# Shared feed-forward weight units: two of the weight differences move from the Vector engine to ScalarE negation plus an accumulating DMA from the GpSimd queue, with the first-stage activation sums shifted by one item

A Trainium2 kernel in raw Bass, reviewed for correctness before it was run.

## The reference

~~~python
import jax, jax.numpy as jnp
from jax import lax
import numpy as np
D_MODEL = 2048
BATCH = 1
SEQ = 256
DEPTH = 1
CHUNK = 64
Q_BLOCK = 128
PLE_DIM = 256
FOX_HEADS = 8
FOX_HEAD_DIM = D_MODEL // 16
GLA_HEADS = 4
GLA_KEY_DIM = D_MODEL // 16
GLA_VAL_DIM = D_MODEL // 8
GLA_GATE_RANK = 16
GLA_GATE_TAU = 16.0
D_FF = ((8 * D_MODEL // 3 + 255) // 256) * 256
EPS = 1e-6
FOX_W = FOX_HEADS * FOX_HEAD_DIM
GLA_KW = GLA_HEADS * GLA_KEY_DIM
GLA_VW = GLA_HEADS * GLA_VAL_DIM
IN_SPLITS = (FOX_W, FOX_W, FOX_W, FOX_HEADS, GLA_KW, GLA_KW, GLA_VW, GLA_VW, GLA_GATE_RANK)
D_IN = sum(IN_SPLITS)
kernel_name = "hybrid_fox_gla_macaron_ple"
def rms_norm(x, g):
    xf = x.astype(jnp.float32)
    y = xf * lax.rsqrt(jnp.mean(xf * xf, axis=-1, keepdims=True) + EPS)
    return (y * g.astype(jnp.float32)).astype(x.dtype)
def swiglu(x, w_gate, w_up, w_down):
    return (jax.nn.silu(x @ w_gate) * (x @ w_up)) @ w_down
def split_cols(t, sizes):
    out, start = [], 0
    for s in sizes:
        out.append(t[..., start:start + s])
        start += s
    return out
def forgetting_attention(q, k, v, log_f):
    b, s, h, d = q.shape
    nb = s // Q_BLOCK
    f_cum = jnp.cumsum(log_f.astype(jnp.float32), axis=1).transpose(0, 2, 1)
    q_blocks = q.reshape(b, nb, Q_BLOCK, h, d).transpose(1, 0, 2, 3, 4)
    fq_blocks = f_cum.reshape(b, h, nb, Q_BLOCK).transpose(2, 0, 1, 3)
    key_pos = jnp.arange(s)
    scale = d ** -0.5
    def block(args):
        q_i, fq_i, i = args
        logits = jnp.einsum('bqhd,bkhd->bhqk', q_i, k).astype(jnp.float32) * scale
        logits = logits + fq_i[..., :, None] - f_cum[:, :, None, :]
        q_pos = i * Q_BLOCK + jnp.arange(Q_BLOCK)
        causal = key_pos[None, :] <= q_pos[:, None]
        logits = jnp.where(causal, logits, -jnp.inf)
        probs = jax.nn.softmax(logits, axis=-1).astype(v.dtype)
        return jnp.einsum('bhqk,bkhd->bqhd', probs, v)
    out = lax.map(block, (q_blocks, fq_blocks, jnp.arange(nb)))
    return out.transpose(1, 0, 2, 3, 4).reshape(b, s, h * d)
def gla_chunk_causal(q, k, v, log_a):
    b, s, h, dk = q.shape
    dv = v.shape[-1]
    nc = s // CHUNK
    def chunks(t):
        return t.astype(jnp.float32).reshape(b, nc, CHUNK, h, t.shape[-1]).transpose(1, 0, 2, 3, 4)
    qc, kc, vc, ac = chunks(q), chunks(k), chunks(v), chunks(log_a)
    a_cum = jnp.cumsum(ac, axis=2)
    a_tot = a_cum[:, :, -1]
    k_dec = kc * jnp.exp(a_tot[:, :, None] - a_cum)
    qc = qc * (dk ** -0.5)
    def step(state, inp):
        q_c, k_c, v_c, a_c = inp
        state = jnp.exp(a_c)[..., None] * state + jnp.einsum('bchk,bchv->bhkv', k_c, v_c)
        o = jnp.einsum('bchk,bhkv->bchv', q_c, state)
        return state, o
    state0 = jnp.zeros((b, h, dk, dv), jnp.float32)
    _, o = lax.scan(step, state0, (qc, k_dec, vc, a_tot))
    return o.transpose(1, 0, 2, 3, 4).reshape(b, s, h, dv)
def setup_inputs(seed: int = 0) -> dict:
    key = jax.random.key(seed)
    ks = iter(jax.random.split(key, 32))
    f32 = jnp.float32
    def w(shape, fan_in):
        return jax.random.normal(next(ks), (DEPTH,) + shape, f32) * (fan_in ** -0.5)
    def gain(shape):
        return 1.0 + 0.05 * jax.random.normal(next(ks), shape, f32)
    def bias(shape, mean=0.0, std=0.01):
        return mean + std * jax.random.normal(next(ks), shape, f32)
    return {
        "x": jax.random.normal(next(ks), (BATCH, SEQ, D_MODEL), f32),
        "p": jax.random.normal(next(ks), (DEPTH, BATCH, SEQ, PLE_DIM), f32),
        "ffn1_norm": gain((DEPTH, D_MODEL)),
        "ffn1_w_gate": w((D_MODEL, D_FF), D_MODEL),
        "ffn1_w_up": w((D_MODEL, D_FF), D_MODEL),
        "ffn1_w_down": w((D_FF, D_MODEL), D_FF),
        "mix_norm": gain((DEPTH, D_MODEL)),
        "w_in": w((D_MODEL, D_IN), D_MODEL),
        "fox_forget_bias": bias((DEPTH, FOX_HEADS), mean=3.0, std=0.1),
        "gla_gate_up": w((GLA_GATE_RANK, GLA_KW), GLA_GATE_RANK),
        "gla_gate_bias": bias((DEPTH, GLA_KW)),
        "gla_head_norm": gain((DEPTH, GLA_VAL_DIM)),
        "w_branch_fox": w((FOX_W, D_MODEL), FOX_W),
        "w_branch_gla": w((GLA_VW, D_MODEL), GLA_VW),
        "w_merge_gate": w((D_MODEL, 2 * D_MODEL), D_MODEL),
        "b_merge_gate": bias((DEPTH, 2 * D_MODEL)),
        "w_out": w((D_MODEL, D_MODEL), D_MODEL),
        "ffn2_norm": gain((DEPTH, D_MODEL)),
        "ffn2_w_gate": w((D_MODEL, D_FF), D_MODEL),
        "ffn2_w_up": w((D_MODEL, D_FF), D_MODEL),
        "ffn2_w_down": w((D_FF, D_MODEL), D_FF),
        "ple_norm": gain((DEPTH, D_MODEL)),
        "w_ple_proj": w((PLE_DIM, D_MODEL), PLE_DIM),
        "w_ple_gate": w((D_MODEL, D_MODEL), D_MODEL),
        "final_norm": gain((D_MODEL,)),
    }
def reference(x, p, ffn1_norm, ffn1_w_gate, ffn1_w_up, ffn1_w_down, mix_norm, w_in,
              fox_forget_bias, gla_gate_up, gla_gate_bias, gla_head_norm,
              w_branch_fox, w_branch_gla, w_merge_gate, b_merge_gate, w_out,
              ffn2_norm, ffn2_w_gate, ffn2_w_up, ffn2_w_down,
              ple_norm, w_ple_proj, w_ple_gate, final_norm):
    b, s, _ = x.shape
    h = x
    for i in range(DEPTH):
        h = h + 0.5 * swiglu(rms_norm(h, ffn1_norm[i]), ffn1_w_gate[i], ffn1_w_up[i], ffn1_w_down[i])
        u = rms_norm(h, mix_norm[i])
        (fq, fk, fv, f_logit, gq, gk, gv, gr, g_down) = split_cols(u @ w_in[i], IN_SPLITS)
        log_f = jax.nn.log_sigmoid((f_logit + fox_forget_bias[i]).astype(jnp.float32))
        y_fox = forgetting_attention(
            fq.reshape(b, s, FOX_HEADS, FOX_HEAD_DIM),
            fk.reshape(b, s, FOX_HEADS, FOX_HEAD_DIM),
            fv.reshape(b, s, FOX_HEADS, FOX_HEAD_DIM),
            log_f.astype(x.dtype))
        log_a = jax.nn.log_sigmoid((g_down @ gla_gate_up[i] + gla_gate_bias[i]).astype(jnp.float32)) / GLA_GATE_TAU
        o_gla = gla_chunk_causal(
            gq.reshape(b, s, GLA_HEADS, GLA_KEY_DIM),
            gk.reshape(b, s, GLA_HEADS, GLA_KEY_DIM),
            gv.reshape(b, s, GLA_HEADS, GLA_VAL_DIM),
            log_a.reshape(b, s, GLA_HEADS, GLA_KEY_DIM))
        o_gla = rms_norm(o_gla, gla_head_norm[i]).reshape(b, s, GLA_VW).astype(x.dtype)
        y_gla = o_gla * jax.nn.silu(gr)
        gates = jax.nn.sigmoid(u @ w_merge_gate[i] + b_merge_gate[i])
        g_fox, g_gla = gates[..., :D_MODEL], gates[..., D_MODEL:]
        merged = g_fox * (y_fox @ w_branch_fox[i]) + g_gla * (y_gla @ w_branch_gla[i])
        h = h + merged @ w_out[i]
        h = h + 0.5 * swiglu(rms_norm(h, ffn2_norm[i]), ffn2_w_gate[i], ffn2_w_up[i], ffn2_w_down[i])
        ple_gate = jax.nn.sigmoid(rms_norm(h, ple_norm[i]) @ w_ple_gate[i])
        h = h + ple_gate * (p[i].astype(h.dtype) @ w_ple_proj[i])
    return rms_norm(h, final_norm)
_drawn_inputs = setup_inputs
def setup_inputs(seed=0):
    import zlib
    import numpy as np
    out = dict(_drawn_inputs(seed))
    spreads = {}
    factors = {'fox_forget_bias': 43.144,
     'gla_gate_bias': 8.0,
     'gla_head_norm': 4.05,
     'b_merge_gate': 8.0,
     'ffn2_norm': 3.282,
     'ple_norm': 143.998}
    for name, (base, spread) in spreads.items():
        noise = np.random.default_rng([zlib.crc32(name.encode()), seed]).standard_normal(out[name].shape)
        drawn = base * np.exp(spread * noise) if base else spread * noise
        out[name] = __import__('jax').numpy.asarray(drawn.astype(out[name].dtype))
    for name, factor in factors.items():
        out[name] = (out[name] * factor).astype(out[name].dtype)
    return out
~~~

## The kernel before

This version passed the check below.

Parts that the change does not touch are left out, as marked.

~~~python
from collections import namedtuple
from contextlib import ExitStack
import numpy as np
import concourse.bass as bass
from concourse import mybir
P = 128
F32 = mybir.dt.float32
F32R = mybir.dt.float32r
ALU = mybir.AluOpType
ACT = mybir.ActivationFunctionType
AX_X = mybir.AxisListType.X
TOK = 256
TT = TOK // P
D = 2048
KD = D // P
FF = 5632
PARTS = (4, 4, 3)
PLE = 256
HEADS = 8
DH = 128
GH = 4
DK = 128
DV = 256
RANK = 16
TAU = 16.0
CHUNK = 64
EPS = 1e-6
COLS = 512
BK = 2
RING = 4
NEG = -3.0e38
FQ, FK, FV, GQ, GK, GV, GR = 0, 8, 16, 24, 28, 32, 40
SLABS = 48
FLOG = 3 * HEADS * DH
GLA0 = FLOG + HEADS
GDOWN = GLA0 + 2 * GH * DK + 2 * GH * DV
THIN = HEADS + RANK
THIN_FOX = 32
FIRST_BLOCKS = 16
UNITS = KD // BK
US, HS = 3, 2
QUADS = 4
TALL = 5
HID = 16
NEXT_OF = {"ffn1": "project", "ffn2": "ple"}
FIRST = {"ffn1": 1, "ffn2": 0}
# ... lines 47 to 55 left out
PAIR = ffn_pairs()
PAIRS = len(PAIR)
LAST_UP = [i for i in range(PAIRS - 1) if PAIR[i].kind == "up" and PAIR[i + 1].kind == "down"]
# ... lines 59 to 83 left out
PHASES = {
# ... lines 85 to 87 left out
PLE_GROUPS = (("E", 0, 0, "acc0"), ("E", 1, 1, "fox"), ("G", 0, 2, "acc2"), ("E", 2, 10, "fox"),
              ("G", 1, 11, "acc0"), ("E", 3, 19, "fox"), ("G", 2, 20, "acc2"), ("G", 3, 28, "acc0"))
TURNS = {"x": 8, "up1": 22, "down1": 8, "branch": 8, "out": 8, "up2": 22, "p": 1, "down2": 8}
# ... lines 91 to 151 left out
def build(nc, x, x_turned, all_gains, p, ffn1_up, ffn1_w_down, w_in,
# ... lines 153 to 155 left out
    BLOCK, GROUP, TURN, END = starts()
    STAGES, AFTER = item_tables(BLOCK)
# ... lines 158 to 166 left out
    ADDED = {}
# ... lines 168 to 171 left out
    ROWS = {"down1": GROUP["ffn1"] + 2 * (PAIRS - 2), "out": GROUP["out"], "down2": GROUP["ffn2"] + 2 * (PAIRS - 2)}
    UP_TURN = {"ffn1": TURN["up1"], "ffn2": TURN["up2"]}
# ... lines 174 to 181 left out
    with ExitStack() as ctx:
        def sb(name, shape, dt=F32):
            return ctx.enter_context(nc.sbuf_tensor(name, shape, dt))
        def shared(*views):
            size, made = 0, []
            for name, shape, dt in views:
                with nc.sbuf_tensor(name, shape, dt) as made_one:
# ... lines 189 to 195 left out
        def sem(name):
            return ctx.enter_context(nc.semaphore(name))
# ... lines 198 to 240 left out
        def hi_quad(name, q):
            return tiles_in(w_hi)[:, 4 * q:4 * q + 4, :] if q < 2 else more(name)[1][:, 4 * q - 4:4 * q, :]
        def tall(name, q, split):
            if q < 2:
                return tiles_in((raw, raw_r)[split])[:, 4 * q:4 * q + 4, :]
# ... lines 246 to 271 left out
        thin_w = y_r[:, 0:8, :].rearrange("p a (b c) -> p (a b) c", c=P)
        gate_up = gates[0:RANK + 1, 5, 0, :]
        down_t = gates[0:32, 5, 1, 0:TOK]
        embedding = ple_room[:, 0:4, :, :]
        final_gain = ple_room[:, 4:6, :, :].rearrange("p g t c -> p (g t c)")
        p_tm = slab[:, 12:14, :, :].rearrange("p a b c -> p (a b c)").rearrange("p (t c) -> p t c", t=TT)
        p_hi, p_lo = slab_r[:, 14:16, :], slab_r[:, 28:30, :]
        acc = [ctx.enter_context(nc.psum_tensor(f"acc{i}", [P, COLS], F32)) for i in range(4)]
        turn_bank = [ctx.enter_context(nc.psum_tensor(f"turn{i}", [P, COLS], F32)) for i in range(2)]
        fox_bank = [ctx.enter_context(nc.psum_tensor(f"fox{i}", [P, COLS], F32)) for i in range(2)]
        x_banks, y_banks = acc, [*turn_bank, *fox_bank]
        def banks_of(name, pair):
            return x_banks if pair % 2 == 0 else y_banks
        tall_full = [sem(f"tall_full{i}") for i in range(TALL)]
        trio_full = [sem(f"trio_full{i}") for i in range(US)]
        steps_made, parts_copied, combined = sem("steps_made"), sem("parts_copied"), sem("combined")
        half_done = sem("half_done")
        sums_made, sums_hi, sums_lo = sem("sums_made"), sem("sums_hi"), sem("sums_lo")
        raw_full = [sem(f"raw_full{i}") for i in range(RING)]
        hi_split = sem("hi_split")
        lo_split = sem("lo_split")
        multiplied = sem("multiplied")
        read_out = sem("read_out")
        turned = sem("turned")
        turned_hi = sem("turned_hi")
        turned_lo = sem("turned_lo")
        x_full = [sem(f"x_full{i}") for i in range(4)]
        x_t_full = [sem(f"x_t_full{i}") for i in range(RING + 1)]
        gains_full = sem("gains_full")
        first_raw, first_hi, first_lo = sem("first_raw"), sem("first_hi"), sem("first_lo")
        warm_ready = sem("warm_ready")
# ... lines 303 to 320 left out
        fox_max, fox_exp, fox_probs, fox_probs_turned = (sem(n) for n in ("fox_max", "fox_exp", "fox_probs", "fox_probs_turned"))
        fox_probs_t, fox_mixed, fox_y_hi, fox_y_lo = (sem(n) for n in ("fox_probs_t", "fox_mixed", "fox_y_hi", "fox_y_lo"))
        gla_q_turned, gla_q_ready, gla_kv, gla_state = (sem(n) for n in ("gla_q_turned", "gla_q_ready", "gla_kv", "gla_state"))
        gla_read, gla_squares, gla_means, gla_rstds = (sem(n) for n in ("gla_read", "gla_squares", "gla_means", "gla_rstds"))
        gla_y, gla_y_turned, gla_y_hi, gla_y_lo = (sem(n) for n in ("gla_y", "gla_y_turned", "gla_y_hi", "gla_y_lo"))
        tail_full = sem("tail_full")
        embedded = sem("embedded")
        gained = sem("gained")
        last_gate = sem("last_gate")
        final_rows, final_squares = sem("final_rows"), sem("final_squares")
        final_means, final_rstds = sem("final_means"), sem("final_rstds")
        out_ready_act, out_ready_dve, stored = sem("out_ready_act"), sem("out_ready_dve"), sem("stored")
        ple_banks = {"acc0": acc[0:2], "acc2": acc[2:4], "fox": fox_bank}
        def chunk_rows(c):
            return slice((c % 2) * CHUNK, (c % 2) * CHUNK + CHUNK), c // 2
        block = ctx.enter_context(nc.Block())
        @block.sync
        def _(sp):
            def slot_free(blk):
                first = blk - blk % RING
                if first in AFTER:
                    sp.wait_ge(multiplied, AFTER[first][0][blk % RING // 2])
                else:
                    sp.wait_ge(lo_split, blk - RING + 1)
            def load(blk, src):
                if blk >= RING:
                    slot_free(blk)
                sp.dma_start(raw[:, blk % RING, :, :], src.rearrange("(k p) c -> p k c", p=P))\
                  .then_inc(raw_full[blk % RING], 32)
            def feed_forward(name, w_up, w_down):
                if name == "ffn1":
                    sp.dma_start(raw[:, 0, 0, :], w_up[0, 0, :, 0, :]).then_inc(first_raw, 16)
                    sp.dma_start(raw[:, 0, 1, :], w_up[0, 0, :, 2, :]).then_inc(raw_full[0], 32)
                    for j in range(1, FIRST_BLOCKS):
                        if j >= RING:
# ... lines 356 to 363 left out
                        if 5 <= j < 9:
                            columns = slice(COLS * (j - 5), COLS * (j - 4))
                            sp.dma_start(h[:, :, columns], x_tm[:, :, columns]).then_inc(x_full[j - 5], 16)
                for stage in STAGES[name]:
                    for it in stage:
# ... lines 369 to 387 left out
                        if it.kind == "S":
                            sp.dma_start(to, source).then_inc(tall_full[it.raw], 16)
                        if it.kind == "A":
                            sp.dma_start(to[:, 0:3:2, :], first).then_inc(tall_full[it.raw], 16)
                            if it.trio_free > 0:
                                sp.wait_ge(multiplied, it.trio_free)
# ... lines 394 to 418 left out
            for t in range(TT):
                for n in range(2):
                    for ready, c in ((out_ready_act, n), (out_ready_dve, 2 + n)):
                        sp.wait_ge(ready, 2 * t + n + 1)
                        columns = slice(COLS * c, COLS * (c + 1))
                        sp.dma_start(out_tm[:, t, columns], h[:, t, columns]).then_inc(stored, 16)
            sp.wait_ge(stored, 16 * 4 * TT)
        @block.gpsimd
        def _(pool):
            def select(ap, pattern, base, channel, fill, op=ALU.is_ge):
                nc.gpsimd.affine_select(out=ap, in_=ap, pattern=pattern, compare_op=op, fill=fill,
                                        base=base, channel_multiplier=channel).then_inc(pool_chain, 1)
            def root(n):
                pool.wait_ge(meansq_done, n + 1)
                nc.gpsimd.tensor_tensor(rstd[:], meansq[:], minus_half[:], ALU.pow).then_inc(rstd_done, 1)
            nc.gpsimd.memset(ident[:], 0.0).then_inc(pool_chain, 1)
            pool.wait_ge(pool_chain, 1)
            select(ident[:], [[-1, P]], 0, 1, 1.0, ALU.not_equal)
            pool.wait_ge(pool_chain, 2)
            nc.gpsimd.memset(minus_half[:], -0.5).then_inc(ident_ready, 1)
            root(0)
            pool.wait_ge(multiplied, BLOCK["project"])
            nc.gpsimd.memset(ones[:], 1.0).then_inc(pool_chain, 1)
            nc.gpsimd.memset(up_to[:], 1.0).then_inc(pool_chain, 1)
            nc.gpsimd.memset(later_in_chunk[:], 1.0).then_inc(pool_chain, 1)
            nc.gpsimd.memset(causal[:], 0.0).then_inc(pool_chain, 1)
            nc.gpsimd.memset(in_chunk[:], 1.0).then_inc(pool_chain, 1)
            pool.wait_ge(pool_chain, 7)
            select(up_to[:], [[1, P]], 0, -1, 0.0)
            select(later_in_chunk[:], [[-1, P]], -1, 1, 0.0)
            select(causal[:, 0:P], [[-1, P]], 0, 1, NEG)
            select(causal[:, 2 * P:3 * P], [[-1, P]], 0, 1, NEG)
            select(in_chunk[:, 0:1], [[0, 1]], CHUNK - 1, -1, 0.0)
            select(in_chunk[:, 1:2], [[0, 1]], -CHUNK, 1, 0.0)
            pool.wait_ge(pool_chain, 13)
            nc.gpsimd.affine_select(out=later_in_chunk[:, 0:CHUNK], in_=later_in_chunk[:, 0:CHUNK], pattern=[[0, CHUNK]],
                                    compare_op=ALU.is_ge, fill=0.0, base=CHUNK - 1, channel_multiplier=-1).then_inc(consts, 1)
            nc.gpsimd.memset(down_t, 1.0).then_inc(pool_chain, 1)
            nc.gpsimd.memset(y_r[:, 0:8, :].bitcast(F32), 0.0).then_inc(thin_zeroed, 1)
            pool.wait_ge(pool_chain, 14)
            pool.dma_start(forget_bias[:], fox_forget_bias[0:1, :].to_broadcast([P, HEADS])).then_inc(thin_full, 16)
            pool.dma_start(thin_raw[:, :, 0:HEADS],
                           w_in[0, :, FLOG:FLOG + HEADS].rearrange("(k p) c -> p k c", p=P)).then_inc(thin_full, 16)
            pool.dma_start(thin_raw[:, :, HEADS:THIN],
                           w_in[0, :, GDOWN:GDOWN + RANK].rearrange("(k p) c -> p k c", p=P)).then_inc(thin_full, 16)
            pool.dma_start(gate_up[0:RANK, :], gla_gate_up[0]).then_inc(thin_full, 16)
            pool.dma_start(gate_up[RANK:RANK + 1, :], gla_gate_bias[0:1, :]).then_inc(thin_full, 16)
            def load_bias(g):
                if g >= 2:
                    pool.wait_ge(read_out, GROUP["merge"] + g - 1)
                pool.dma_start(merge_bias[:, g % 2, :],
                               b_merge_gate[0:1, COLS * g:COLS * (g + 1)].to_broadcast([P, COLS]))\
                    .then_inc(bias_full[g % 2], 16)
            def load_behind(head):
                if head >= 2:
                    pool.wait_ge(fox_biased, head - 1)
                pool.dma_start(behind_row[:, head % 2, :], cum_rows[head:head + 1, :].to_broadcast([P, TOK]))\
                    .then_inc(behind_full[head % 2], 16)
            def bias_scores(head):
                pool.wait_ge(behind_full[head % 2], 16 * (head // 2 + 1))
                if head >= 2:
                    pool.wait_ge(fox_max, head - 1)
                row, to = behind_row[:, head % 2, :], fox_bias[:, head % 2, :]
                nc.gpsimd.tensor_tensor(to[:, 0:P], causal[:, 0:P], row[:, 0:P], ALU.add)
                nc.gpsimd.tensor_tensor(to[:, P:3 * P], causal[:, P:3 * P], row[:, :], ALU.add).then_inc(fox_biased, 1)
            root(1)
            load_bias(0)
            load_bias(1)
            pool.wait_ge(cum_copied, 1)
            pool.dma_start(cum_rows, thin_rows[0:HEADS, :]).then_inc(cum_stored, 16)
            pool.wait_ge(cum_stored, 16)
            load_behind(0)
            load_behind(1)
            bias_scores(0)
            load_behind(2)
            bias_scores(1)
            load_behind(3)
            for g in range(1, 8):
                if g % 2 == 0:
                    pool.wait_ge(gla_means, g // 2)
                    nc.gpsimd.tensor_tensor(gla_rstd[:], gla_meansq[:], minus_half[:], ALU.pow).then_inc(gla_rstds, 1)
                if g + 1 < 8:
                    load_bias(g + 1)
                    bias_scores(g + 1)
                if g + 3 < 8:
                    load_behind(g + 3)
            pool.wait_ge(gla_means, 4)
            nc.gpsimd.tensor_tensor(gla_rstd[:], gla_meansq[:], minus_half[:], ALU.pow).then_inc(gla_rstds, 1)
            root(2)
            last_part = next(i for i, pair in enumerate(PAIR) if pair.part == len(PARTS) - 1)
            pool.wait_ge(multiplied, STAGES["ffn2"][last_part][0].at)
            pool.dma_start(p_tm, p[0, 0].rearrange("(t p) c -> p t c", p=P)).then_inc(tail_full, 16)
            pool.wait_ge(multiplied, BLOCK["ple"])
            pool.dma_start(final_gain, final_norm.rearrange("(a d) -> a d", a=1).to_broadcast([P, D])).then_inc(tail_full, 16)
            root(3)
            for t in range(TT):
                pool.wait_ge(final_means, t + 1)
                nc.gpsimd.tensor_tensor(rstd[:, t:t + 1], meansq[:, t:t + 1], minus_half[:, t:t + 1], ALU.pow)\
                    .then_inc(final_rstds, 1)
        @block.scalar
        def _(act):
            chain = [0]
            def after_own(ins):
                chain[0] += 1
                ins.then_inc(act_chain, 1)
                act.wait_ge(act_chain, chain[0])
            def split(blk, slot, full):
                act.wait_ge(raw_full[slot], 32 * full)
                if not isinstance(blk, int) or blk >= RING:
                    act.wait_ge(multiplied, split_after(blk) if isinstance(blk, int) else blk - RING + 1)
                nc.scalar.activation(w_hi[:, slot, :, :], raw[:, slot, :, :], ACT.Copy).then_inc(hi_split, 1)
            def splits(blk, j0, j1, full=None):
                for j in range(j0, j1):
                    if full is None:
                        split(blk + j, (blk + j) % RING, filled(blk + j))
                    else:
                        split(blk + j, j % RING, full + j // RING)
            def turn_gained(t, hi, kt, gain):
                act.wait_ge(turned, t + 1 - TURNS["x"])
                for k in range(2):
# ... lines 539 to 553 left out
            def silu(after, name, pair):
                act.wait_ge(multiplied, after)
                banks = banks_of(name, pair)
                if UP_TURN[name] + 2 * PAIR[pair].n > TURNS["x"]:
                    act.wait_ge(turned, UP_TURN[name] + 2 * PAIR[pair].n - TURNS["x"])
                for ct in range(2):
                    for t in range(TT):
                        last = nc.scalar.activation(scratch[:, t, ct * TOK:(ct + 1) * TOK], banks[2 * ct + t][:, 0:TOK], ACT.Silu,
                                                    scale=rstd[:, t:t + 1])
                    last.then_inc(silu_done, 1)
            def split_item(name, it):
                if it.kind == "S":
                    act.wait_ge(tall_full[it.raw], 16 * it.raw_count)
                if it.kind == "A":
                    act.wait_ge(steps_made, it.step)
                act.wait_ge(multiplied, it.quad_free)
                at = 0
                for of in raw_parts(name, it):
                    n = of.shape[1]
                    last = nc.scalar.activation(hi_quad(name, it.quad)[:, at:at + n, :], of, ACT.Copy)
                    at += n
                last.then_inc(hi_split, item_counts(name, it))
            def copy_parts(name, pair):
                last_shared = [it for it in STAGES[name][pair - 1 - FIRST[name]] if it.kind == "A"][-1]
                act.wait_ge(multiplied, last_shared.at + 1)
                if split_sums_so_far[0] > 0:
                    act.wait_ge(sums_lo, split_sums_so_far[0])
                banks = banks_of(name, pair)
                if ADDED[name, pair] > 1:
                    act.wait_ge(combined, ADDED[name, pair] - 1)
                nc.scalar.activation(m1_copy, banks[0][:, :], ACT.Copy)
                nc.scalar.activation(m5_copy, banks[2][:, :], ACT.Copy).then_inc(parts_copied, 1)
            split_sums_so_far = [0]
            def split_sums(name, pair, u):
                n = sum_number(name, pair, u)
                act.wait_ge(sums_made, n + 1)
                nc.scalar.activation(sums_of(pair, u)[0], m1_copy.rearrange("p (s c) -> p s c", s=4), ACT.Copy).then_inc(sums_hi, 1)
                split_sums_so_far[0] = n + 1
            def turn_hidden(name, pair):
                for ct in range(2):
                    t = UP_TURN[name] + 2 * PAIR[pair].n + ct
                    act.wait_ge(turned, t + 1 - TURNS["x"])
                    kt, bank = PAIR[pair].kt0 + 2 * ct, banks_of(name, pair)[2 * ct][:, :].rearrange("p (k c) -> p k c", k=2)
                    if kt < BK * HS:
                        nc.scalar.activation(hid_full[:, kt // BK, :, :], bank, ACT.Copy)
                    nc.scalar.activation(slab_r[:, kt:kt + 2, :], bank, ACT.Copy).then_inc(turned_hi, 1)
            def feed_forward(name, normed, hi, gain, rows=None, p_turn=False):
                for n, stage in enumerate(STAGES[name]):
                    i = FIRST[name] + n
                    for k, it in enumerate(stage):
                        split_item(name, it)
                        if k == 0 and shared_units(name, i):
                            copy_parts(name, i)
                        if k == 1 and i > 0 and PAIR[i - 1].kind == "up":
                            if i == 1:
                                act.wait_ge(rstd_done, normed)
                            silu(stage[0].at, name, i - 1)
                        if k == 1 and n == 0 and rows:
                            rows()
                        if n == 0 and 2 <= k <= 4:
                            split_sums(name, i + 1, k - 2)
                        if k == turned_at(stage) and i > 0 and PAIR[i - 1].kind == "up":
                            turn_hidden(name, i - 1)
                        if i + 1 in LAST_UP and k == sum_made_at(i) + 1:
                            split_sums(name, i + 2, 0)
                        if i in LAST_UP and k == 3:
                            split_sums(name, i + 1, 1)
                        if i == PAIRS - 1 and k == 3:
                            if p_turn:
                                turn_plain(TURN["p"], TURN["p"] % 2, p_hi)
                            turn_rows("down" + name[-1], 0, hi, gain)
                        if i == PAIRS - 1 and k == 5:
                            turn_rows("down" + name[-1], 1, hi, gain)
            def turn_rows(name, c, hi, gain):
                act.wait_ge(read_out, ROWS[name] + c + 1)
                act.wait_ge(sumsq_done, 4 * {"down1": 1, "out": 2, "down2": 3}[name] + c)
# ... lines 630 to 642 left out
            act.wait_ge(first_raw, 16)
            nc.scalar.activation(w_hi[:, 0, 0, :], raw[:, 0, 0, :], ACT.Copy).then_inc(first_hi, 1)
            act.wait_ge(gains_full, 16)
            act.wait_ge(x_t_full[0], 16)
            x_part(0).then_inc(first_hi, 1)
            act.wait_ge(raw_full[0], 32)
            nc.scalar.activation(w_hi[:, 0, 1, :], raw[:, 0, 1, :], ACT.Copy).then_inc(hi_split, 1)
            x_part(1)
            for j in range(1, 8):
# ... lines 652 to 664 left out
            b, g0 = BLOCK["project"], GROUP["project"]
            def project_out(after, bank, slab0, func=ACT.Copy):
                act.wait_ge(multiplied, after)
                for t in range(TT):
# ... lines 669 to 689 left out
            nc.scalar.activation(thin_w[:, :, 0:RANK], thin_raw[:, :, HEADS:THIN], ACT.Copy)
            nc.scalar.activation(thin_w[:, :, THIN_FOX:THIN_FOX + HEADS], thin_raw[:, :, 0:HEADS], ACT.Copy).then_inc(thin_hi_done, 1)
            with act.Fori(3, 4) as i:
                two_groups(i)
# ... lines 694 to 697 left out
            act.wait_ge(thin_mult, 1)
            nc.scalar.activation(thin_rows[:], fox_bank[0][:, 0:TOK], ACT.Copy).then_inc(thin_copied, 1)
            splits(start, 6, 8)
            start += 8
# ... lines 702 to 708 left out
            act.wait_ge(cum_mult, 1)
            nc.scalar.activation(thin_rows[0:HEADS, :], fox_bank[0][0:HEADS, 0:TOK], ACT.Copy, scale=-1.0).then_inc(cum_copied, 1)
            act.wait_ge(decay_mult, 1)
            for t in range(TT):
# ... lines 713 to 721 left out
            for t in range(TT):
                nc.scalar.activation(scratch[:, t, :], fox_bank[t][:, :], ACT.Exp, scale=1.0 / TAU)
            nc.scalar.activation(decay[:], turn_bank[0][:, 0:4 * GH], ACT.Exp, scale=1.0 / TAU).then_inc(suffix_exp, 1)
            splits(start, 7, 8)
            def fox_qk_copy(head):
                act.wait_ge(fox_turned, head + 1)
                nc.scalar.activation(qk_t[:, 0:TOK], fox_bank[0][:, 0:TOK], ACT.Copy, scale=DH ** -0.5)
                nc.scalar.activation(qk_t[:, TOK:], fox_bank[0][:, TOK:], ACT.Copy).then_inc(fox_qk, 1)
            def fox_exponentials(head):
                act.wait_ge(fox_max, head + 1)
# ... lines 732 to 823 left out
            def ple_gate(c):
# ... lines 825 to 828 left out
                for t in range(TT):
                    nc.scalar.activation(scratch[:, t, :], ple_banks[banks][t][:, :], ACT.Sigmoid,
                                         scale=rstd[:, t:t + 1]).then_inc(sigmoid_done, 1)
            def ple_embedding(c):
                _, _, first, banks = next(x for x in PLE_GROUPS if x[:2] == ("E", c))
# ... lines 834 to 872 left out
            for t in range(TT):
                act.wait_ge(last_gate, t + 1)
                nc.scalar.activation(scratch[:, t, :], ple_banks[PLE_GROUPS[-1][3]][t][:, :], ACT.Sigmoid,
                                     scale=rstd[:, t:t + 1]).then_inc(sigmoid_done, 1)
                act.wait_ge(final_rows, t + 1)
                nc.scalar.activation(turn_bank[t][:, :], h[:, t, 3 * COLS:], ACT.Square,
# ... lines 879 to 881 left out
                for c in (0, 1):
                    nc.scalar.activation(h[:, t, COLS * c:COLS * (c + 1)], embedding[:, c, t, :], ACT.Copy,
                                         scale=rstd[:, t:t + 1]).then_inc(out_ready_act, 1)
        @block.vector
        def _(dve):
            chain = [0]
            def after_own(ins):
                chain[0] += 1
                ins.then_inc(dve_chain, 1)
                dve.wait_ge(dve_chain, chain[0])
            def split(blk, slot):
                dve.wait_ge(hi_split, blk + 1)
                nc.vector.tensor_tensor(w_lo[:, slot, :, :], raw[:, slot, :, :], w_hi[:, slot, :, :].bitcast(F32),
                                        ALU.subtract).then_inc(lo_split, 1)
            def splits(blk, j0, j1, slot0=None):
                for j in range(j0, j1):
                    split(blk + j, (blk + j) % RING if slot0 is None else (slot0 + j) % RING)
            def turn_gained(t, hi, lo, kt, gain):
                dve.wait_ge(turned_hi, t + 1)
                for k in range(2):
# ... lines 902 to 906 left out
            def turn_plain(t, bank, hi_ap, lo_ap):
                dve.wait_ge(turned_hi, t + 1)
                nc.vector.tensor_tensor(lo_ap, turn_bank[bank][:, :].rearrange("p (k c) -> p k c", k=2),
                                        hi_ap.bitcast(F32), ALU.subtract).then_inc(turned_lo, 1)
            def mean_square(n):
                dve.wait_ge(sumsq_done, 4 * n + 4)
                after_own(nc.vector.tensor_reduce(meansq[:], sumsq[:], AX_X, ALU.add))
                nc.vector.tensor_scalar(meansq[:], meansq[:], 1.0 / D, EPS, ALU.mult, ALU.add).then_inc(meansq_done, 1)
            silus = [0]
            def hidden_out(name, pair):
# ... lines 917 to 925 left out
            def turn_hidden(name, pair):
                for ct in range(2):
                    t, kt = UP_TURN[name] + 2 * PAIR[pair].n + ct, PAIR[pair].kt0 + 2 * ct
                    dve.wait_ge(turned_hi, t + 1)
                    nc.vector.tensor_tensor(slab_r[:, HID + kt:HID + kt + 2, :],
                                            banks_of(name, pair)[2 * ct][:, :].rearrange("p (k c) -> p k c", k=2),
                                            slab_r[:, kt:kt + 2, :].bitcast(F32), ALU.subtract).then_inc(turned_lo, 1)
            def split_item(name, it):
                dve.wait_ge(hi_split, it.at + 1)
                at = 0
                for of, to in zip(raw_parts(name, it), lo_parts(name, it)):
                    n = of.shape[1]
                    last = nc.vector.tensor_tensor(to, of, hi_quad(name, it.quad)[:, at:at + n, :].bitcast(F32), ALU.subtract)
                    at += n
                last.then_inc(lo_split, item_counts(name, it))
            def make_steps(name, it):
                dve.wait_ge(tall_full[it.raw], 16 * it.raw_count)
                dve.wait_ge(trio_full[it.trio], 16 * it.trio_count)
                q, later = tall(name, it.raw, 0), later_tiles(name, it.trio, 0)
                w21, w22 = later[0][:, 0, :], later[0][:, 1, :]
                t4 = later[0][:, 2, :] if len(later) == 1 else later[1][:, 0, :]
                after_own(nc.vector.tensor_tensor(q[:, 1, :], q[:, 2, :], q[:, 0, :], ALU.subtract))
                nc.vector.tensor_tensor(q[:, 2, :], w22, q[:, 2, :], ALU.subtract)
                after_own(nc.vector.tensor_tensor(q[:, 3, :], w22, q[:, 1, :], ALU.subtract))
                nc.vector.tensor_tensor(t4, w21, q[:, 3, :], ALU.subtract).then_inc(steps_made, 1)
            last_added = [0]
            def combine(name, pair):
                last_added[0] = ADDED[name, pair]
                dve.wait_ge(parts_copied, ADDED[name, pair])
                c11, c21, c12, c22 = banks_of(name, pair)
                after_own(nc.vector.tensor_tensor(m1_copy, c22[:, :], m1_copy, ALU.add))
                nc.vector.tensor_tensor(c12[:, :], c12[:, :], m1_copy, ALU.add)
                after_own(nc.vector.tensor_tensor(c21[:, :], c21[:, :], m1_copy, ALU.add))
                nc.vector.tensor_tensor(c22[:, :], c21[:, :], m5_copy, ALU.add).then_inc(combined, 1)
            def make_sums(name, pair, u, hi=None, lo=None):
                if last_added[0] > 0:
                    dve.wait_ge(combined, last_added[0])
                if PAIR[pair].kind == "down":
# ... lines 964 to 974 left out
                after_own(nc.vector.tensor_tensor(to[:, 1, :], to[:, 0, :], a11, ALU.subtract))
                nc.vector.tensor_tensor(to[:, 3, :], a12, to[:, 1, :], ALU.subtract).then_inc(sums_made, 1)
                dve.wait_ge(sums_made, sum_number(name, pair, u) + 1)
            def split_sums(name, pair, u):
                n = sum_number(name, pair, u)
                dve.wait_ge(sums_hi, n + 1)
                to_hi, to_lo = sums_of(pair, u)
                nc.vector.tensor_tensor(to_lo, m1_copy.rearrange("p (s c) -> p s c", s=4), to_hi.bitcast(F32),
                                        ALU.subtract).then_inc(sums_lo, 1)
                dve.wait_ge(sums_lo, n + 1)
            def add_rows(c, banks, factor):
# ... lines 986 to 990 left out
            def rows_out(c, after, factor):
                dve.wait_ge(multiplied, after)
                add_rows(c, acc[2 * (c % 2):2 * (c % 2) + 2], factor)
            def turn_rows(name, c, hi, lo, gain):
                for k in range(2):
                    turn_gained(TURN[name] + 2 * c + k, hi, lo, 4 * c + 2 * k, gain)
            def feed_forward(name, hi, lo, next_hi, next_lo, gain, first_rows=None, later_rows=None, p_turn=False):
                for n, stage in enumerate(STAGES[name]):
                    i = FIRST[name] + n
                    for k, it in enumerate(stage):
                        if k + 1 < len(stage) and stage[k + 1].kind == "A":
                            make_steps(name, stage[k + 1])
                        split_item(name, it)
                        if k == 0 and n == 0 and first_rows:
                            first_rows()
                        if k == 0 and shared_units(name, i):
                            combine(name, i)
                        if k == 1 and i > 0 and PAIR[i - 1].kind == "up":
                            hidden_out(name, i - 1)
                        if k == 1 and i > 0 and PAIR[i - 1].kind == "down":
                            dve.wait_ge(multiplied, stage[0].at)
                            for ct in range(2):
                                add_rows(2 * PAIR[i - 1].n + ct, banks_of(name, i - 1)[2 * ct:2 * ct + 2], 0.5)
                        if k == 1 and n == 0 and later_rows:
                            later_rows()
                        if n == 0 and 2 <= k <= 4:
                            split_sums(name, i + 1, k - 2)
                        if n == 0 and 1 <= k <= 3:
                            make_sums(name, i + 1, k - 1, hi, lo)
                        if k == turned_at(stage) and i > 0 and PAIR[i - 1].kind == "up":
                            turn_hidden(name, i - 1)
                        if i + 1 in LAST_UP and k == sum_made_at(i):
                            make_sums(name, i + 2, 0)
                        if i + 1 in LAST_UP and k == sum_made_at(i) + 1:
                            split_sums(name, i + 2, 0)
                        if i in LAST_UP and k == 2:
                            make_sums(name, i + 1, 1)
                        if i in LAST_UP and k == 3:
                            split_sums(name, i + 1, 1)
                        if i == PAIRS - 1 and k == 3:
                            if p_turn:
                                turn_plain(TURN["p"], TURN["p"] % 2, p_hi, p_lo)
                            turn_rows("down" + name[-1], 0, next_hi, next_lo, gain)
                        if i == PAIRS - 1 and k == 5:
                            turn_rows("down" + name[-1], 1, next_hi, next_lo, gain)
                dve.wait_ge(half_done, 1 if name == "ffn1" else 2)
                add_rows(2, banks_of(name, PAIRS - 1)[0:2], 0.5)
            def x_part(kt):
# ... lines 1039 to 1075 left out
            nc.vector.tensor_tensor(thin_w[:, :, fox_lo], thin_raw[:, :, 0:HEADS], thin_w[:, :, fox_columns].bitcast(F32),
                                    ALU.subtract).then_inc(thin_lo_done, 1)
            with dve.Fori(7, 10) as i:
                splits(b + 8 * i, 0, 8, 0)
# ... lines 1080 to 1095 left out
            nc.vector.scalar_tensor_tensor(out=log_f[:], in0=z, scalar=0.0, in1=thin_e[:],
                                           op0=ALU.min, op1=ALU.subtract).then_inc(log_f_done, 1)
            splits(start, 3, 5)
            dve.wait_ge(down_turned, 1)
# ... lines 1100 to 1135 left out
            def fox_result(head):
                dve.wait_ge(fox_y_hi, head + 1)
                nc.vector.tensor_tensor(slab_r[:, FK + head, :], fox_bank[1][:, 0:TOK],
                                        slab_r[:, FQ + head, :].bitcast(F32), ALU.subtract).then_inc(fox_y_lo, 1)
            def gla_update(g):
                pair, c = g // 4, g % 4
# ... lines 1142 to 1670 left out
_INS = ["x", "x_turned", "all_gains", "p", "ffn1_up", "ffn1_w_down", "w_in",
# ... lines 1672 to 1686 left out
def kernel(**inputs):
# ... lines 1688 to 1692 left out
    for name in _INS:
        a = np.ascontiguousarray(given[name])
        arrays[f"in_{name}"] = a
        args.append(nc.dram_tensor(f"in_{name}", a.shape, mybir.dt.from_np(a.dtype), kind="ExternalInput").ap())
    args.append(nc.dram_tensor("cum_rows", (HEADS, TOK), F32, kind="Internal").ap())
    args.append(nc.dram_tensor("out_0", (1, TOK, D), F32, kind="ExternalOutput").ap())
# ... lines 1699 to 1702 left out
~~~

## The change

In every shared ("A") item the Vector engine formed four weight combinations before splitting them. The change takes two of them off that engine. ScalarE writes `-w11` and `-w12` into tiles 1 and 2 of the raw quad three items ahead, and a GpSimd-issued DMA with `accum_op=ALU.add` adds `w12` and `w22` from DRAM, which leaves `w12 - w11` and `w22 - w12`. The Vector engine then waits for the DMA and makes only the last two combinations. The sums of the first stage are made and split one item later to fit the new load on the engines.

~~~diff
--- before.py
+++ after.py
@@ -283,8 +283,9 @@
         def banks_of(name, pair):
             return x_banks if pair % 2 == 0 else y_banks
         tall_full = [sem(f"tall_full{i}") for i in range(TALL)]
         trio_full = [sem(f"trio_full{i}") for i in range(US)]
+        negated, added = sem("negated"), sem("added")
         steps_made, parts_copied, combined = sem("steps_made"), sem("parts_copied"), sem("combined")
         half_done = sem("half_done")
         sums_made, sums_hi, sums_lo = sem("sums_made"), sem("sums_hi"), sem("sums_lo")
         raw_full = [sem(f"raw_full{i}") for i in range(RING)]
@@ -332,8 +333,17 @@
         out_ready_act, out_ready_dve, stored = sem("out_ready_act"), sem("out_ready_dve"), sem("stored")
         ple_banks = {"acc0": acc[0:2], "acc2": acc[2:4], "fox": fox_bank}
         def chunk_rows(c):
             return slice((c % 2) * CHUNK, (c % 2) * CHUNK + CHUNK), c // 2
+        def second_columns(it, w_up, w_down):
+            pair = PAIR[it.pair]
+            if pair.kind == "up":
+                return w_up[pair.n, it.unit][:, 1:4:2, :]
+            r = (pair.kt0 + BK * it.unit) * P
+            columns = slice(2 * COLS * pair.n + COLS, 2 * COLS * (pair.n + 1))
+            return w_down[0, r:r + BK * P, columns].rearrange("(k p) c -> p k c", p=P)
+        def shared_items(name):
+            return [it for stage in STAGES[name] for it in stage if it.kind == "A"]
         block = ctx.enter_context(nc.Block())
         @block.sync
         def _(sp):
             def slot_free(blk):
@@ -430,14 +440,20 @@
                                         base=base, channel_multiplier=channel).then_inc(pool_chain, 1)
             def root(n):
                 pool.wait_ge(meansq_done, n + 1)
                 nc.gpsimd.tensor_tensor(rstd[:], meansq[:], minus_half[:], ALU.pow).then_inc(rstd_done, 1)
+            def add_second_columns(name, w_up, w_down):
+                for it in shared_items(name):
+                    pool.wait_ge(negated, it.step)
+                    pool.dma_start(tall(name, it.raw, 0)[:, 1:3, :], second_columns(it, w_up, w_down), accum_op=ALU.add)\
+                        .then_inc(added, 16)
             nc.gpsimd.memset(ident[:], 0.0).then_inc(pool_chain, 1)
             pool.wait_ge(pool_chain, 1)
             select(ident[:], [[-1, P]], 0, 1, 1.0, ALU.not_equal)
             pool.wait_ge(pool_chain, 2)
             nc.gpsimd.memset(minus_half[:], -0.5).then_inc(ident_ready, 1)
             root(0)
+            add_second_columns("ffn1", ffn1_up, ffn1_w_down)
             pool.wait_ge(multiplied, BLOCK["project"])
             nc.gpsimd.memset(ones[:], 1.0).then_inc(pool_chain, 1)
             nc.gpsimd.memset(up_to[:], 1.0).then_inc(pool_chain, 1)
             nc.gpsimd.memset(later_in_chunk[:], 1.0).then_inc(pool_chain, 1)
@@ -504,8 +520,9 @@
                     load_behind(g + 3)
             pool.wait_ge(gla_means, 4)
             nc.gpsimd.tensor_tensor(gla_rstd[:], gla_meansq[:], minus_half[:], ALU.pow).then_inc(gla_rstds, 1)
             root(2)
+            add_second_columns("ffn2", ffn2_up, ffn2_w_down)
             last_part = next(i for i, pair in enumerate(PAIR) if pair.part == len(PARTS) - 1)
             pool.wait_ge(multiplied, STAGES["ffn2"][last_part][0].at)
             pool.dma_start(p_tm, p[0, 0].rearrange("(t p) c -> p t c", p=P)).then_inc(tail_full, 16)
             pool.wait_ge(multiplied, BLOCK["ple"])
@@ -572,8 +589,13 @@
                     n = of.shape[1]
                     last = nc.scalar.activation(hi_quad(name, it.quad)[:, at:at + n, :], of, ACT.Copy)
                     at += n
                 last.then_inc(hi_split, item_counts(name, it))
+            def negate(name, it):
+                act.wait_ge(tall_full[it.raw], 16 * it.raw_count)
+                q = tall(name, it.raw, 0)
+                nc.scalar.activation(q[:, 1, :], q[:, 0, :], ACT.Copy, scale=-1.0)
+                nc.scalar.activation(q[:, 2, :], q[:, 2, :], ACT.Copy, scale=-1.0).then_inc(negated, 1)
             def copy_parts(name, pair):
                 last_shared = [it for it in STAGES[name][pair - 1 - FIRST[name]] if it.kind == "A"][-1]
                 act.wait_ge(multiplied, last_shared.at + 1)
                 if split_sums_so_far[0] > 0:
@@ -601,18 +623,20 @@
                 for n, stage in enumerate(STAGES[name]):
                     i = FIRST[name] + n
                     for k, it in enumerate(stage):
                         split_item(name, it)
+                        if k + 3 < len(stage) and stage[k + 3].kind == "A":
+                            negate(name, stage[k + 3])
                         if k == 0 and shared_units(name, i):
                             copy_parts(name, i)
                         if k == 1 and i > 0 and PAIR[i - 1].kind == "up":
                             if i == 1:
                                 act.wait_ge(rstd_done, normed)
                             silu(stage[0].at, name, i - 1)
                         if k == 1 and n == 0 and rows:
                             rows()
-                        if n == 0 and 2 <= k <= 4:
-                            split_sums(name, i + 1, k - 2)
+                        if n == 0 and 3 <= k <= 5:
+                            split_sums(name, i + 1, k - 3)
                         if k == turned_at(stage) and i > 0 and PAIR[i - 1].kind == "up":
                             turn_hidden(name, i - 1)
                         if i + 1 in LAST_UP and k == sum_made_at(i) + 1:
                             split_sums(name, i + 2, 0)
@@ -943,10 +967,9 @@
                 dve.wait_ge(trio_full[it.trio], 16 * it.trio_count)
                 q, later = tall(name, it.raw, 0), later_tiles(name, it.trio, 0)
                 w21, w22 = later[0][:, 0, :], later[0][:, 1, :]
                 t4 = later[0][:, 2, :] if len(later) == 1 else later[1][:, 0, :]
-                after_own(nc.vector.tensor_tensor(q[:, 1, :], q[:, 2, :], q[:, 0, :], ALU.subtract))
-                nc.vector.tensor_tensor(q[:, 2, :], w22, q[:, 2, :], ALU.subtract)
+                dve.wait_ge(added, 16 * it.step)
                 after_own(nc.vector.tensor_tensor(q[:, 3, :], w22, q[:, 1, :], ALU.subtract))
                 nc.vector.tensor_tensor(t4, w21, q[:, 3, :], ALU.subtract).then_inc(steps_made, 1)
             last_added = [0]
             def combine(name, pair):
@@ -1012,12 +1035,12 @@
                             for ct in range(2):
                                 add_rows(2 * PAIR[i - 1].n + ct, banks_of(name, i - 1)[2 * ct:2 * ct + 2], 0.5)
                         if k == 1 and n == 0 and later_rows:
                             later_rows()
+                        if n == 0 and 3 <= k <= 5:
+                            split_sums(name, i + 1, k - 3)
                         if n == 0 and 2 <= k <= 4:
-                            split_sums(name, i + 1, k - 2)
-                        if n == 0 and 1 <= k <= 3:
-                            make_sums(name, i + 1, k - 1, hi, lo)
+                            make_sums(name, i + 1, k - 2, hi, lo)
                         if k == turned_at(stage) and i > 0 and PAIR[i - 1].kind == "up":
                             turn_hidden(name, i - 1)
                         if i + 1 in LAST_UP and k == sum_made_at(i):
                             make_sums(name, i + 2, 0)
~~~

## The check

The check is the build for the chip, then a run in the instruction-level simulator with its race detector on. The run must end, and the outputs must be finite and agree with the reference within bounds. The ways it can end:

A. it passes
B. a data race: two accesses to the same memory (SBUF, PSUM or DRAM) that nothing orders, a PSUM bank conflict among them
C. a semaphore race: a wait that different increments can meet, or an increment or clear that is not ordered with a wait and can change what the wait sees
D. deadlock or hang: instructions wait on each other for ever, whether the build finds the cycle, the simulator stops, or the run times out
E. NaN or inf turns up in an output or on the way
F. wrong values: finite, but they differ from the reference by more than the check allows
G. a read of memory that was never written or still holds another tile's data, or an access out of bounds
H. the build refuses the kernel: no space, an operand or instruction that the hardware rules do not allow, or a check of the builder such as low-precision accumulation
I. the chip stops the program with an error

## The review, before the run

**Values.** Before, `q1 = q2 - q0` and `q2 = w22 - q2`. Now `negate` gives `-w11` and `-w12`, and the DMA adds `second_columns`. For up pairs that is `[:, 1:4:2, :]`; the first block loads indices 0 and 2 as the two k tiles of the first column half, so 1 and 3 are `w12` and `w22`. For down pairs the second 512 columns are viewed as `(k p) c -> p k c`, again `w12`, `w22`. Both sides are [128, 2, 512] fp32. Negation is exact, so rounding is unchanged. The meaning of `kt0` in down pairs rests on omitted lines.

**Rules.** An accumulating DMA must be issued from GpSimd, and it is. There is no cast, and each destination element is named once.

**Quad tiles 1 and 2.**
- ScalarE writes them after `tall_full[it.raw]`, and the load behind that count follows the previous occupant's release.
- The DMA follows `pool.wait_ge(negated, it.step)`, which sits on the second of two in-order activations.
- The Vector engine reads after `dve.wait_ge(added, 16 * it.step)`.
- ScalarE's split follows `steps_made`.
- The chain is sound if `added` really means that this item's DMA has landed.

**Deadlock.** `stage[k + 3].kind == "A"` never negates an A item at positions 0 to 2, whereas `make_steps` covers positions from 1. Shared items of pair i+1 use the bank set of pair i-1. They must follow that pair's silu, `hidden_out` and `turn_hidden`, so they very probably start at 3 or later; `STAGES` is not shown.

`root(0)` and `root(2)` precede the Pool loops. The statistics they need must exist before the first silu, and for `root(2)` the hooks make them at items 0 and 1 of stage 0. The load of `p` now waits for all ffn2 additions, which should still be before its transpose in the last stage.

**Shifted sums.** Make at k = 2..4 and split at k = 3..5 keep split before make on the Vector engine, and ScalarE moves by the same amount. `m1_copy` is still split before it is overwritten. Each unit's number is unchanged.

**`added`, the least trusted place.** All accumulating DMAs of both feed-forwards increment this one semaphore by 16, and the Vector engine waits at every intermediate multiple. That is safe only if DMA s+1 cannot start before the wait for DMA s has passed.

Pool waits only for `negated` between issues and never for completion. An ordinary up stage has 8 units, 3 of them shared, so about 5 S items and 3 A items. For A items at j, j+1, j+2, ScalarE negates at j-3, j-2 and j-1. The Vector engine waits for the first DMA at j-1, and ScalarE first depends on that through `steps_made` at j. Nothing in those three ScalarE steps depends on the first DMA having landed.

An alternating layout j, j+2 negates the second at j-1, still before j. A spacing of 3 would serialize them, because `split_item` precedes `negate`, but three A items in positions 7 to 9 cannot all be spaced by 3.

So two or three 512 KiB additions can be in flight on one count. A wait for 16·s can be met by some of DMA s's increments plus early ones from DMA s+1. The Trainium skill's page "DMA: Bandwidth & Descriptors" says each of up to 16 engines posts its own +1, and asks for one semaphore per in-flight slot. Being on one queue does not order completions.

The kernel's other loads by slot follow that rule: `tall_full`, `trio_full`, `raw_full`, `x_full`, `bias_full` and `behind_full` are arrays by slot. `added` is the exception, and no other line closes it. The race detector should object to the wait, before or instead of any visible wrong value.

`negated` has one in-order producer and is safe.

Chances: A 0.24, B 0.07, C 0.56, D 0.07, E 0.005, F 0.02, G 0.01, H 0.02, I 0.005.

Forecast: C

## The result

The version failed with a semaphore race.

~~~text
SemaphoreRace: DVE (I-4559) waits for semaphore $109 added >= 16, which can be met by Pool (I-1308) (incremented it to 16) and also by Pool (I-1310) (incremented it to 32): on hardware the wait may pass after either.
~~~

## The repair

A later version passed the same check. Against the failing version:

~~~diff
--- before.py
+++ after.py
@@ -278,19 +278,19 @@
         p_hi, p_lo = slab_r[:, 14:16, :], slab_r[:, 28:30, :]
         acc = [ctx.enter_context(nc.psum_tensor(f"acc{i}", [P, COLS], F32)) for i in range(4)]
         turn_bank = [ctx.enter_context(nc.psum_tensor(f"turn{i}", [P, COLS], F32)) for i in range(2)]
         fox_bank = [ctx.enter_context(nc.psum_tensor(f"fox{i}", [P, COLS], F32)) for i in range(2)]
         x_banks, y_banks = acc, [*turn_bank, *fox_bank]
         def banks_of(name, pair):
             return x_banks if pair % 2 == 0 else y_banks
         tall_full = [sem(f"tall_full{i}") for i in range(TALL)]
         trio_full = [sem(f"trio_full{i}") for i in range(US)]
-        negated, added = sem("negated"), sem("added")
+        negated, added = sem("negated"), [sem(f"added{i}") for i in range(TALL)]
         steps_made, parts_copied, combined = sem("steps_made"), sem("parts_copied"), sem("combined")
         half_done = sem("half_done")
         sums_made, sums_hi, sums_lo = sem("sums_made"), sem("sums_hi"), sem("sums_lo")
         raw_full = [sem(f"raw_full{i}") for i in range(RING)]
         hi_split = sem("hi_split")
         lo_split = sem("lo_split")
         multiplied = sem("multiplied")
         read_out = sem("read_out")
         turned = sem("turned")
@@ -337,18 +337,22 @@
         def second_columns(it, w_up, w_down):
             pair = PAIR[it.pair]
             if pair.kind == "up":
                 return w_up[pair.n, it.unit][:, 1:4:2, :]
             r = (pair.kt0 + BK * it.unit) * P
             columns = slice(2 * COLS * pair.n + COLS, 2 * COLS * (pair.n + 1))
             return w_down[0, r:r + BK * P, columns].rearrange("(k p) c -> p k c", p=P)
         def shared_items(name):
             return [it for stage in STAGES[name] for it in stage if it.kind == "A"]
+        ADDED_COUNT, by_slot = {}, [0] * TALL
+        for it in shared_items("ffn1") + shared_items("ffn2"):
+            by_slot[it.raw] += 1
+            ADDED_COUNT[it.step] = by_slot[it.raw]
         block = ctx.enter_context(nc.Block())
         @block.sync
         def _(sp):
             def slot_free(blk):
                 first = blk - blk % RING
                 if first in AFTER:
                     sp.wait_ge(multiplied, AFTER[first][0][blk % RING // 2])
                 else:
                     sp.wait_ge(lo_split, blk - RING + 1)
@@ -439,19 +443,19 @@
                 nc.gpsimd.affine_select(out=ap, in_=ap, pattern=pattern, compare_op=op, fill=fill,
                                         base=base, channel_multiplier=channel).then_inc(pool_chain, 1)
             def root(n):
                 pool.wait_ge(meansq_done, n + 1)
                 nc.gpsimd.tensor_tensor(rstd[:], meansq[:], minus_half[:], ALU.pow).then_inc(rstd_done, 1)
             def add_second_columns(name, w_up, w_down):
                 for it in shared_items(name):
                     pool.wait_ge(negated, it.step)
                     pool.dma_start(tall(name, it.raw, 0)[:, 1:3, :], second_columns(it, w_up, w_down), accum_op=ALU.add)\
-                        .then_inc(added, 16)
+                        .then_inc(added[it.raw], 16)
             nc.gpsimd.memset(ident[:], 0.0).then_inc(pool_chain, 1)
             pool.wait_ge(pool_chain, 1)
             select(ident[:], [[-1, P]], 0, 1, 1.0, ALU.not_equal)
             pool.wait_ge(pool_chain, 2)
             nc.gpsimd.memset(minus_half[:], -0.5).then_inc(ident_ready, 1)
             root(0)
             add_second_columns("ffn1", ffn1_up, ffn1_w_down)
             pool.wait_ge(multiplied, BLOCK["project"])
             nc.gpsimd.memset(ones[:], 1.0).then_inc(pool_chain, 1)
@@ -962,19 +966,19 @@
                     last = nc.vector.tensor_tensor(to, of, hi_quad(name, it.quad)[:, at:at + n, :].bitcast(F32), ALU.subtract)
                     at += n
                 last.then_inc(lo_split, item_counts(name, it))
             def make_steps(name, it):
                 dve.wait_ge(tall_full[it.raw], 16 * it.raw_count)
                 dve.wait_ge(trio_full[it.trio], 16 * it.trio_count)
                 q, later = tall(name, it.raw, 0), later_tiles(name, it.trio, 0)
                 w21, w22 = later[0][:, 0, :], later[0][:, 1, :]
                 t4 = later[0][:, 2, :] if len(later) == 1 else later[1][:, 0, :]
-                dve.wait_ge(added, 16 * it.step)
+                dve.wait_ge(added[it.raw], 16 * ADDED_COUNT[it.step])
                 after_own(nc.vector.tensor_tensor(q[:, 3, :], w22, q[:, 1, :], ALU.subtract))
                 nc.vector.tensor_tensor(t4, w21, q[:, 3, :], ALU.subtract).then_inc(steps_made, 1)
             last_added = [0]
             def combine(name, pair):
                 last_added[0] = ADDED[name, pair]
                 dve.wait_ge(parts_copied, ADDED[name, pair])
                 c11, c21, c12, c22 = banks_of(name, pair)
                 after_own(nc.vector.tensor_tensor(m1_copy, c22[:, :], m1_copy, ALU.add))
                 nc.vector.tensor_tensor(c12[:, :], c12[:, :], m1_copy, ALU.add)
~~~

## Which parts matter

Each of these was run through the same check:

- only the part of the repair at lines 346 to 346 (from `block = ctx.enter_context(nc.Block())`) of the failing version: failed with a semaphore race, as before

## Why

**The fault.** One semaphore counted the completions of DMAs that can be in flight together. It was declared as `negated, added = sem("negated"), sem("added")`. Every accumulating DMA ended with `.then_inc(added, 16)`, and the Vector engine waited with `dve.wait_ge(added, 16 * it.step)`. That wait is safe only if the DMA of the next step cannot increment before the wait for this step has passed, or before this step's DMA is complete. No printed line provides either.

**The order of events.** The Pool loop `add_second_columns` does two things per trip: `pool.wait_ge(negated, it.step)` and the `dma_start`. It never waits for its own DMA.

ScalarE's `negate` raises `negated` three items ahead, after `tall_full[it.raw]`. It does not wait for `added`. ScalarE first depends on the Vector engine's wait for a shared item at `act.wait_ge(steps_made, it.step)`, when it splits that item. By then it can already have negated the next shared item.

So Pool can issue the second DMA while the first has not landed and the Vector engine has not yet passed its wait.

**The message.** No other line increments `added`, and each trip adds 16. The DMA that took it to 16 is therefore the first trip (I-1308), and the one that took it to 32 is the second (I-1310). The wait `added >= 16` is `16 * it.step` with step 1. The detector found the second increment unordered with that wait, so either increment can meet it.

**The repair.** Three edits carry it:
- `added` becomes `[sem(f"added{i}") for i in range(TALL)]`;
- the DMA increments `added[it.raw]`;
- the Vector engine waits on `added[it.raw]` for `16 * ADDED_COUNT[it.step]`.

The table `ADDED_COUNT` supplies the per-slot count. The third edit needs it, because several slots now share the run of steps. It counts only "A" items, since "S" items issue no accumulating DMA.

Run alone, the part at line 346 (the table) failed with a semaphore race as before. That is expected, because nothing reads the table until the wait is changed. The other three edits were not run separately. No line of the repair concerns anything else.

**Cure or silence.** It is a cure. Two additions in flight at once belong to different raw slots, so each wait now counts only the DMAs of its own slot.

Within one slot, the next addition needs that item's `negated`. ScalarE raises it after the slot has been reloaded (`tall_full[it.raw]`). If the two items of a slot are at least three apart, ScalarE has also already split the older one behind `steps_made`, which follows the Vector engine's wait. The slot assignment and the load's release waits are in lines left out. The passing run under the race detector is the evidence that this order holds.

**Not settled.** The failing version stopped at the detector, so no run shows whether its values would have been wrong. Whether a Pool wait on the previous addition would also satisfy the check is not run.

## On a chip

It could do harm on a chip: the +1s that the second addition's engines post early can fill the count to 16 while the first has not fully landed, and `make_steps` would then read tile 1 of the quad with `w12` not yet added to `-w11` in places and build wrong combinations from it. This rests on the Trainium skill's page "DMA: Bandwidth & Descriptors", which reports stale partitions measured on trn2 when two DMAs in flight shared a semaphore; no chip run of this kernel is shown.

## The review in hindsight

The forecast was right. The deciding step was "Pool waits only for `negated` between issues and never for completion", followed by walking ScalarE: negations run at j-3, j-2 and j-1, while ScalarE first depends on the Vector engine's wait at j. Comparing `added` with the per-slot arrays `tall_full`, `raw_full` and `bias_full` pointed to the same line and to the repair that was later made.

One statement was looser than it reads. "That is safe only if DMA s+1 cannot start before the wait for DMA s has passed" leaves out the other safe order, in which DMA s+1 is issued only after DMA s has completed. That did not change the outcome, since neither order is provided. "Nothing in those three ScalarE steps depends on the first DMA having landed" was stated without walking the hooks in `feed_forward`, but the printed `split_sums` hooks bear it out: at item k they wait for sums that the Vector engine makes at item k-1, which follow `make_steps` for item k at the latest.

## What to carry to other kernels

When a step moves from an engine to a DMA, check its completion count against how many such DMAs can be in flight, not only that the totals add up. A wait for an intermediate multiple of 16 on a shared semaphore needs proof that the next DMA cannot increment before the wait has passed or the earlier DMA has completed; one queue and issue order do not give it. Where several can be in flight, use one semaphore per buffer slot with a count per slot, check that a slot's next DMA cannot be issued before the wait on its last one has passed, and change the declaration, the increment and the wait together.
